# A change to a kernel

A Trainium2 kernel in Tile. Each change is traced through the code before it is run; then its result is given, and at the end why.

## The inputs

From the reference program:

~~~python
D_MODEL = 2048
BATCH = 1
SEQ = 512
DEPTH = 2
GRID_W = 64
EPS = 1e-6
A_HEADS = 8
A_DK = 128
A_DV = 128
A_CHUNK = 64
CONV_W = 5
B_HEADS = 8
B_KV_HEADS = 2
B_HD = 128
Q_BLOCK = 128
ROPE_THETA = 10000.0
C_WIDTH = 2048
C_GROUPS = 16
C_CHUNK = 128
A_W = A_HEADS * A_DK
B_W = B_HEADS * B_HD
B_KV_W = B_KV_HEADS * B_HD
IN0_SIZES = (A_W, A_W, A_HEADS * A_DV, A_HEADS * A_DV, 4 * A_HEADS, B_W, B_KV_W, B_KV_W, B_W)
kernel_name = "hybrid_deltanet_gqa_gmlp_encoder"
_drawn_inputs = setup_inputs
def setup_inputs(seed: int = 0) -> dict:
    key = jax.random.key(seed)
    ks = jax.random.split(key, 20)
    ne = (DEPTH + 1) // 2
    no = DEPTH // 2
    f32 = jnp.float32
    def nrm(k, shape, scale):
        return jax.random.normal(k, shape, f32) * scale
    in0 = sum(IN0_SIZES)
    x = nrm(ks[0], (BATCH, SEQ, D_MODEL), 1.0)
    norm0_g = 1.0 + nrm(ks[1], (ne, D_MODEL), 0.02)
    w_in0 = nrm(ks[2], (ne, D_MODEL, in0), D_MODEL ** -0.5)
    conv0_w = nrm(ks[3], (ne, CONV_W, 3 * A_W), CONV_W ** -0.5)
    a_log0 = jnp.log(jax.random.uniform(ks[4], (ne, 2, A_HEADS), f32, 1.0, 16.0))
    dt = jnp.exp(jax.random.uniform(ks[5], (ne, 2, A_HEADS), f32, math.log(1e-3), math.log(1e-1)))
    dt_bias0 = dt + jnp.log(-jnp.expm1(-dt))
    a_onorm_g0 = 1.0 + nrm(ks[6], (ne, A_DV), 0.02)
    b_qnorm_g0 = 1.0 + nrm(ks[7], (ne, B_HD), 0.02)
    b_knorm_g0 = 1.0 + nrm(ks[8], (ne, B_HD), 0.02)
    w_out0 = nrm(ks[9], (ne, A_HEADS * A_DV + B_W, D_MODEL), (A_HEADS * A_DV + B_W) ** -0.5)
    norm1_g = 1.0 + nrm(ks[10], (no, D_MODEL), 0.02)
    w_in1 = nrm(ks[11], (no, D_MODEL, 3 * C_WIDTH), D_MODEL ** -0.5)
    c_ln_g1 = 1.0 + nrm(ks[12], (no, C_WIDTH), 0.02)
    c_ln_b1 = nrm(ks[13], (no, C_WIDTH), 0.02)
    c_ws1 = nrm(ks[14], (no, C_GROUPS, C_CHUNK, C_CHUNK), C_CHUNK ** -0.5)
    c_bs1 = 1.0 + nrm(ks[15], (no, C_GROUPS, C_CHUNK), 0.01)
    w_out1 = nrm(ks[16], (no, C_WIDTH, D_MODEL), C_WIDTH ** -0.5)
    return {"x": x, "norm0_g": norm0_g, "w_in0": w_in0, "conv0_w": conv0_w, "a_log0": a_log0,
            "dt_bias0": dt_bias0, "a_onorm_g0": a_onorm_g0, "b_qnorm_g0": b_qnorm_g0,
            "b_knorm_g0": b_knorm_g0, "w_out0": w_out0, "norm1_g": norm1_g, "w_in1": w_in1,
            "c_ln_g1": c_ln_g1, "c_ln_b1": c_ln_b1, "c_ws1": c_ws1, "c_bs1": c_bs1, "w_out1": w_out1}
def setup_inputs(seed=0):
    import zlib
    import numpy as np
    out = dict(_drawn_inputs(seed))
    spreads = {}
    factors = {'norm0_g': 3.696,
     'a_onorm_g0': 5.965,
     'b_qnorm_g0': 8.0,
     'b_knorm_g0': 8.0,
     'norm1_g': 3.789,
     'c_ln_g1': 8.0,
     'c_ln_b1': 8.0,
     'c_bs1': 8.0}
    for name, (base, spread) in spreads.items():
        noise = np.random.default_rng([zlib.crc32(name.encode()), seed]).standard_normal(out[name].shape)
        drawn = base * np.exp(spread * noise) if base else spread * noise
        out[name] = jnp.asarray(drawn.astype(out[name].dtype))
    for name, factor in factors.items():
        out[name] = (out[name] * factor).astype(out[name].dtype)
    return out
~~~

## The kernel

This version passes the check below. Parts that the changes do not touch are left out, as marked.

~~~python
from contextlib import ExitStack
import concourse.bass as bass
import concourse.tile as tile
from concourse import mybir
from concourse.masks import make_identity
from concourse._compat import with_exitstack
F32 = mybir.dt.float32
F32R = mybir.dt.float32r
AF = mybir.ActivationFunctionType
ALU = mybir.AluOpType
AX = mybir.AxisListType
P = 128
D = 2048
T = 512
NT = T // P
KT = D // P
H = 8
C = 64
NC = T // C
EPS = 1e-6
RSQ = 128.0 ** -0.5
@with_exitstack
def encoder(ctx: ExitStack, tc: tile.TileContext, x, norm0_g, w_in0, conv0_w, a_log0, dt_bias0,
# ... lines 24 to 28 left out
    wi0, wo0, wi1, wo1 = w_in0[0], w_out0[0], w_in1[0], w_out1[0]
    sb = ctx.enter_context(tc.tile_pool(name="sb", bufs=1))
    ps = ctx.enter_context(tc.tile_pool(name="ps", bufs=1, space=bass.MemoryType.PSUM))
    dr = ctx.enter_context(tc.tile_pool(name="dr", bufs=1, space=bass.MemoryType.DRAM))
    n_ = [0]
    def uid(s):
        n_[0] += 1
        return f"{s}_{n_[0]}"
    def big(s, shape, dt=F32):
        return sb.tile(shape, dt, tag="big", bufs=8, name=uid(s))
    def m4(s, shape, dt=F32):
        return sb.tile(shape, dt, tag="m4", bufs=6, name=uid(s))
    def st(s, shape, dt=F32):
        return sb.tile(shape, dt, tag="st", bufs=12, name=uid(s))
    def tiny(s, shape):
        return sb.tile(shape, F32, tag="tiny", bufs=8, name=uid(s))
    def acc(s="acc"):
        return ps.tile([P, 512], F32, tag="acc", bufs=4, name=uid(s))
    def aux(s="aux"):
        return ps.tile([P, 512], F32, tag="aux", bufs=2, name=uid(s))
    def chain(s="chain"):
        return ps.tile([P, 512], F32, tag="chain", bufs=2, name=uid(s))
    def cst(s, shape, dt=F32):
        return sb.tile(shape, dt, tag=s, bufs=1, name=s)
    mm = nc.tensor.matmul
    ident = cst("ident", [P, P])
    make_identity(nc, ident)
    nhalf = cst("nhalf", [P, 16])
    nc.gpsimd.memset(nhalf, -0.5)
    ones = cst("ones", [P, P])
    nc.gpsimd.memset(ones, 1.0)
    def rsqrt(o, i):
        nc.gpsimd.tensor_tensor(o, i, nhalf[: i.shape[0], : i.shape[1]], op=ALU.pow)
    def transpose(o, i, k=P):
        nc.tensor.transpose(out=o, in_=i, identity=ident[:k, :k])
    al_d = dr.tile([3, 16, T], F32, name="al_d")
    kv_d = dr.tile([T, 2, 1024], F32, name="kv_d")
    g1_d = dr.tile([2, H, 4, C, C], F32, name="g1_d")
    g2_d = dr.tile([2, H, 4, C, C], F32, name="g2_d")
    u_d = dr.tile([P, 2, C * C], F32, name="u_d")
    e_d = dr.tile([3, P, 1024], F32, name="e_d")
    o_d = dr.tile([2, T, 1024], F32, name="o_d")
    ag_d = dr.tile([T, 1024], F32, name="ag_d")
    bg_d = dr.tile([H, P, T], F32, name="bg_d")
    bq_d = dr.tile([T, 1024], F32, name="bq_d")
# ... lines 74 to 79 stand in the diff
        def add(self, gen, par=False, first=False):
            self.todo.insert(0 if first else len(self.todo), [gen, 0, par])
        def active(self):
            n = 1
            while n < min(self.width, len(self.todo)) and self.todo[n][2] and self.todo[n - 1][2]:
                n += 1
            return self.todo[:n]
        def busy(self):
            return any(z[1] <= 1 for z in self.active())
        def run(self, budget, w=1.0):
            for z in self.active():
                z[1] -= w
            self.credit = min(self.credit + budget, 1.0)
            while self.credit > 0:
                z = next((z for z in self.active() if z[1] < 0.35), None)
                if z is None:
                    self.credit = min(self.credit, 0.0)
                    return
                try:
                    c = next(z[0])
                except StopIteration:
                    self.todo.remove(z)
                    continue
                if c < 0:
                    z[1] = -c
                else:
                    self.credit -= c
        def drain(self):
            while self.todo:
                self.run(1.0)
# ... lines 110 to 116 stand in the diff
    def stored(key, wait=4):
        pend.append([wait, None, key, None])
    def tick(w=1.0):
        for z in pend:
            z[0] -= w
        while pend and pend[0][0] < 0.35:
            _, dst, src, eng = pend.pop(0)
            if dst is None:
                done.add(src)
            else:
                eng.dma_start(dst, src)
    def sub(w, dve):
        dve *= w
        tick(w)
        if front.busy() and back.busy():
            f = 0.75 if ("scan", 1) in done else 0.35 if len(front.todo) <= 4 else 0.45 if "W" in done else 0.55
            front.run(f * dve, w)
            back.run((1.0 - f) * dve, w)
        else:
# ... lines 136 to 141 stand in the diff
    group("A2", wi0, 3776, 352)
    for nm, c0 in (("K0", 1024), ("K1", 1536), ("Q0", 0), ("Q1", 512)):
        group(nm, wi0, c0, 512, True)
    cols_of = {"V0": (2048, 512, True), "V1": (2560, 512, True), "A0": (3072, 352, False), "A1": (3424, 352, False),
               "BQ0": (4128, 512, False), "BQ1": (4640, 512, False), "BKV": (5152, 512, False)}
    ORD = "V0 BQ0 V1 BQ1 BKV A0 A1".split()
    for nm in ORD:
        group(nm, wi0, *cols_of[nm])
    for nm, c0 in (("BG0", 5664), ("BG1", 6176)):
# ... lines 151 to 195 stand in the diff
        def part(i, b):
            last = i == i0 + KT - 1
            if tail is None or b < 3:
                part_(i, b, banks[b], slice(0, n))
                if last:
                    evac(b, banks[b])
                return
            for c, bank in ((0, banks[3]), (256, half)):
                part_(i, b, bank, slice(c, c + 256))
                if last:
                    tail(b, bank[:, 0:256], c)
        def part_(i, b, bank, cs):
            hi, lo = splits[i]
            ah, al = act(i - i0)
            f, l = i == i0, i == i0 + KT - 1
            s = slice(b * P, (b + 1) * P)
            pt = bank[:, :cs.stop - cs.start]
            if tr:
                mm(pt, lhsT=hi[:, s], rhs=ah, start=f, stop=False)
                mm(pt, lhsT=hi[:, s], rhs=al, start=False, stop=False)
                mm(pt, lhsT=lo[:, s], rhs=ah, start=False, stop=l)
            else:
                mm(pt, lhsT=ah[:, s], rhs=hi[:, cs], start=f, stop=False)
                mm(pt, lhsT=ah[:, s], rhs=lo[:, cs], start=False, stop=False)
                mm(pt, lhsT=al[:, s], rhs=hi[:, cs], start=False, stop=l)
        tl = LOOK + 1 if tail is not None else 0
        for i in range(i0, i0 + KT - tl):
            for z in range(LOOK + 1 if i else 1):
                split(i + z)
            if late is not None and i == i0 + 10:
                late()
            if func is not None and i == i0 + 12:
                warm(func)
            for b in range(4):
                if first is not None and (b == 2 or i == 0 and b == 1):
                    next(first, None)
                part(i, b)
                sub(n / 512, rate)
            splits.pop(i)
        if tl:
            ks = range(i0 + KT - tl, i0 + KT)
            for i in ks:
                split(i)
            for b in range(4):
# ... lines 240 to 245 stand in the diff
    rows = st("rows", [P, P])
    cvr = st("cvr", [P, P])
    def load_x(c0, n):
        for i in range(2):
            nc.sync.dma_start(xts[i][:, :, c0:c0 + n],
                              x2[i * 256:(i + 1) * 256, c0:c0 + n].rearrange("(t p) c -> p t c", p=P))
    for qi in range(2):
        raws[qi] = sb.tile([P, 2, 512], F32, tag="raw", bufs=3, name=uid("raw"))
    def load_half(k):
        _, w, c0, n, _ = groups[0]
        nc.scalar.dma_start(raws[k // 2][:, k % 2, :n], w[k * P:(k + 1) * P, c0:c0 + n])
    nc.scalar.dma_start(rows[0:16], norm0_g[0].rearrange("(k p) -> k p", p=P))
# ... lines 258 to 260 left out
    warm(AF.Silu)
    load_x(512, 256)
    load_raw(2)
    load_x(768, 256)
    load_x(1024, 512)
    load_x(1536, 512)
    nc.gpsimd.dma_start(rows[16:32], norm1_g[0].rearrange("(k p) -> k p", p=P))
    nc.gpsimd.dma_start(rows[32:48], c_bs1[0])
    nc.gpsimd.dma_start(rows[48:49], a_onorm_g0[0:1, :])
    nc.gpsimd.dma_start(cvr[0:120], conv0_w[0].rearrange("j (b p) -> (j b) p", p=P))
    cols = cst("cols", [P, 33])
# ... lines 272 to 277 stand in the diff
        pt = chain("xk") if k % 2 else aux("xk")
        for t in range(NT):
            transpose(pt[:, t * P:(t + 1) * P], xts[t // 2][:, t % 2, k * P:(k + 1) * P])
        g = gcol[:, k:k + 1]
        hi = hT_h[k // 8][:, k % 8, :]
        nc.scalar.activation(hi, pt, AF.Copy, scale=g)
        nc.vector.scalar_tensor_tensor(hT_l[k // 8][:, k % 8, :], pt, g, hi.bitcast(F32), ALU.mult, ALU.subtract)
    def x_sq(q, t):
        jk = m4("jk", [P, 512])
        nc.scalar.activation(jk, xts[t // 2][:, t % 2, q * 512:(q + 1) * 512], AF.Square, accum_out=ssx[:, t, q:q + 1])
    def busy_pe(n):
        pt = aux("idle")
        for _ in range(n):
            mm(pt[:, 0:P], lhsT=ones, rhs=ones, start=True, stop=True)
    AHEAD = 2
    busy_pe(5)
    pc = chain("pc")
    transpose(pc[:, 0:16], rows[0:16, :], 16)
    nc.vector.tensor_copy(gcol, pc[:, 0:16])
    busy_pe(2)
    split(0)
    x_turn(0)
    busy_pe(4)
    def start():
        x_turn(1)
        split(1)
        yield
        x_sq(0, 0)
        for k in range(1, KT):
            if k + AHEAD - 1 < KT:
                x_turn(k + AHEAD - 1)
            x_sq(k // 4, k % 4)
            if k < KT - 1:
# ... lines 311 to 317 stand in the diff
        transpose(pcol[:, 128:248], cvr[0:120, :], 120)
        nc.vector.tensor_copy(cols, pcol[:, 16:49])
        nc.vector.tensor_copy(taps, pcol[:, 128:248])
        yield
    def norm_row():
        dg = st("dg0", [P, NT, P])
        for t in range(NT):
            nc.vector.tensor_scalar(dg[:, t, :], ident, rs0[:, t:t + 1], None, ALU.mult)
        yield -3
        pt = aux()
        for t in range(NT):
            mm(pt[:, t * P:(t + 1) * P], lhsT=ones, rhs=dg[:, t, :], start=True, stop=True)
        nc.scalar.copy(rs0B, pt)
        yield 0.5
    def act_in(hs, ls):
        def f(k):
            return hs[k // 8][:, k % 8, :], ls[k // 8][:, k % 8, :]
        return f
    act0 = act_in(hT_h, hT_l)
    al_ps = []
    def evac_ag(c0, n):
        def f(t, pt):
            na = min(n, 1024 - c0)
            s = st("ag", [P, 352])
            nc.scalar.activation(s[:, :na], pt[:, :na], AF.Silu, scale=rs0[:, t:t + 1])
            spill(ag_d[t * P:(t + 1) * P, c0:c0 + na], s[:, :na])
            if n > na:
                if not al_ps:
                    al_ps.append(st("al", [P, NT, 64]))
                    nc.gpsimd.memset(al_ps[0], 0.0)
                nc.vector.tensor_scalar(al_ps[0][:, t, :].rearrange("p (g z) -> p g z", g=2)[:, :, 0:16],
                                        pt[:, na:na + 32].rearrange("p (g z) -> p g z", g=2), rs0[:, t:t + 1], None,
                                        ALU.mult)
# ... lines 351 to 357 left out
        nc.scalar.activation(v, s, AF.Copy, scale=tp(2))
# ... lines 359 to 369 left out
    def sumsq(src, h, z):
        nc.scalar.activation(z.rearrange("p (c e i) -> p c e i", e=2, i=C), src, AF.Square)
        yield -3
        pt = aux("ssq")
        for t in range(NT):
            transpose(pt[:, t * P:(t + 1) * P], z[:, t * P:(t + 1) * P])
        nc.vector.tensor_reduce(sstat[:, h, :], pt.rearrange("p (t d) -> p t d", t=NT), AX.X, ALU.add)
        yield 0.6
    def spill_nat(src4, j, h):
        yield -3
        pt = aux()
        for t in range(NT):
            transpose(pt[:, t * P:(t + 1) * P], src4(t))
        s = st("nat", [P, NT, P])
        nc.scalar.copy(s, pt.rearrange("p (t d) -> p t d", t=NT))
        yield -5
        nc.sync.dma_start(kv_d[:, j, h * P:(h + 1) * P].rearrange("(t p) d -> p t d", p=P), s)
    def force(key):
        n = 0
        while key not in done:
            n += 1
            assert n < 3000, key
            tick()
# ... lines 393 to 398 stand in the diff
    def conv_gen(kind, g, b, s):
        h = g * 4 + b
        yield from conv_gen_(kind, g, b, s)
        done.add((kind, h))
    def conv_gen_(kind, g, b, s):
        h = g * 4 + b
        if kind == "v":
            yield from conv_silu("v", 16 + h, s, s)
            yield from spill_nat(lambda t: s[:, t * P:(t + 1) * P], 1, h)
            return
        kv = kqT[g][:, b].rearrange("p (c e) i -> p c e i", e=4)
        dst = kv[:, :, 1:3, :] if kind == "k" else kv[:, :, 0::3, :]
        yield from conv_silu(kind, (8 if kind == "k" else 0) + h, s, dst)
        if kind == "q":
            yield from sumsq(dst, h, s)
        else:
            flat = kqT[g][:, b].rearrange("p c i -> p (c i)")
            yield from spill_nat(lambda t: flat[:, t * 256 + 64:t * 256 + 192], 0, h)
    def evac_conv(kind, g):
        def f(b, pt):
            s = st("cs", [P, T])
            nc.vector.tensor_mul(s, pt, rs0B)
            front.add(conv_gen(kind, g, b, s), True)
        return f
    def evac_bg(g):
        def f(b, pt):
            s = st("bg", [P, T])
            nc.vector.tensor_mul(s, pt, rs0B)
            spill(bg_d[g * 4 + b], s)
# ... lines 428 to 435 left out
    def batch():
# ... lines 437 to 446 left out
        pt = aux()
        for t in range(NT):
            transpose(pt[0:64, t * P:(t + 1) * P], al_ps[0][:, t, :])
        al = st("alr", [64, T])
# ... lines 451 to 464 left out
        for d in range(2):
            for e in range(2):
                q = d * 64 + e * 32
                src = al_d[:, d * 8:d * 8 + 8, :].rearrange("j h (c f) -> j h c f", f=P)[:, :, :, e * C:(e + 1) * C]
# ... lines 469 to 471 left out
        gam, eg, egl, c1, c3 = (bsA[:, i, :] for i in range(8, 13))
        e_, r_, s_, s2, p_, sp = (bsB[:, i, :] for i in range(2, 8))
# ... lines 474 to 476 left out
        nc.scalar.activation(e_, e_, AF.Exp, scale=-1.0)
# ... lines 478 to 512 left out
        for z, (r0, k0) in enumerate(blks):
# ... lines 514 to 523 left out
        for dq, _, _ in dqs:
# ... lines 525 to 527 left out
        for z, (r0, k0) in enumerate(blks):
# ... lines 529 to 593 left out
        for i, (src, _, _) in enumerate(tabs):
# ... lines 595 to 598 left out
        pt = aux()
# ... lines 600 to 604 left out
        for dst, src in ((um[f, h0, h0], W[f, 2]), (um[f, h1, h1], M[f, 1]), (um[b, h0, h0], M[b, 0]),
                         (um[b, h1, h1], W[b, 1])):
            nc.gpsimd.dma_start(dst, src)
        for i, (_, dst, sw) in enumerate(tabs):
# ... lines 609 to 621 left out
        at = [((slice(k0, k0 + B), slice(r0, r0 + B)), (slice(r0, r0 + B), slice(k0, k0 + B))) for r0, k0 in blks]
# ... lines 623 to 649 left out
    def merge(d, eb, dst):
        yield -4
        for w in (1, 0, 2):
            src = e_d[w, d * 64:d * 64 + 64, :].rearrange("q x -> (q x)").rearrange("(g p i) -> p g i", p=P, i=32)
# ... lines 654 to 656 left out
        src = eb[1]
        for w in range(2):
# ... lines 659 to 668 left out
            src = z
# ... lines 670 to 696 left out
    def scan():
# ... lines 698 to 709 left out
        def load(it):
            if it >= len(steps):
                return
            g, s = steps[it]
            cf, cb, rf, rb = halves(s)
            ta = TA[it % 2]
            kv = m4("kv", [P, 2, 512])
            for d, c, r in ((0, cf, rf), (1, cb, rb)):
                for w in range(2):
                    nc.sync.dma_start(ta[r, w, :, r], uv[d, c % 2, c // 2, w][:, g * 4:g * 4 + 4, :])
                nc.sync.dma_start(kv[r], kv_d[c * C:(c + 1) * C, :, g * 512:(g + 1) * 512])
            slab[it] = (ta, kv, st("ob", [P, 4, P]))
        def s1(it, b):
# ... lines 723 to 729 left out
            R = wk[:, 0, :]
# ... lines 731 to 751 left out
        def s3(it, b, pt, wk):
# ... lines 753 to 818 left out
        def f(t, pt):
            z = st("bq", [P, 512])
            nc.scalar.activation(z, pt, AF.Copy, scale=rs0[:, t:t + 1])
            spill(bq_d[t * P:(t + 1) * P, g * 512:(g + 1) * 512], z)
        return f
    def evac_bkv(t, pt):
# ... lines 825 to 827 left out
        vh = kTV[0][:, 2, t * 256:(t + 1) * 256]
# ... lines 829 to 857 left out
    def rope(i):
        w, _ = heads[i]
        tb = att[0]
# ... lines 861 to 914 left out
    def attention():
        N = H * NT
# ... lines 917 to 949 left out
        def turn(i):
            m, t = divmod(i, 2)
            p, _ = items.pop(i)
            if t == 0:
                pts[m] = [m4("pT", [P, NT, 256], F32R) for _ in range(2)]
            pp = aux("at")
            for k in range(NT):
                transpose(pp[:, k * P:(k + 1) * P], p[:, k * P:(k + 1) * P])
            pv = pp.rearrange("p (k q) -> p k q", k=NT)
            hi = pts[m][0][:, :, t * P:(t + 1) * P]
# ... lines 960 to 980 left out
        at = {}
# ... lines 982 to 996 left out
    def yb_in():
# ... lines 998 to 1001 left out
        def load():
            nonlocal ready
            while ready < H and ("yb", ready) in done:
                nc.sync.dma_start(yo[:, ready, :], yb_d[ready])
                nc.sync.dma_start(sg[:, ready, :], bg_d[ready])
                ready += 1
# ... lines 1008 to 1026 left out
    def ya_out(g):
# ... lines 1028 to 1031 left out
        def load(t):
            if t < NT:
                ld[t] = [st(z, [P, 4, P]) for z in ("of", "ob2", "ag2")]
                for z, src in zip(ld[t], (o_d[0], o_d[1], ag_d)):
                    nc.sync.dma_start(z, src[t * P:(t + 1) * P, gs].rearrange("p (h d) -> p h d", h=4))
        load(0)
        yield -8
        for t in range(NT):
# ... lines 1040 to 1052 left out
            r2 = tiny("ro2", [P, 4])
            rsqrt(r2, r)
            yield -2
            nc.vector.tensor_tensor(ag, ag, r2.unsqueeze(2).to_broadcast([P, 4, P]), op=ALU.mult)
# ... lines 1057 to 1061 left out
            pv = pt.rearrange("p (a t) -> p a t", a=4)
            hi = yaT[g][:, 0, :, ts]
            nc.scalar.activation(hi, pv, AF.Copy, scale=cols[:, 32:33])
            yield -1
            nc.vector.scalar_tensor_tensor(yaT[g][:, 1, :, ts], pv, cols[:, 32:33], hi.bitcast(F32), ALU.mult, ALU.subtract)
            yield 0.6
        done.add(("ya", g))
    proj("A2", act0, evac_ag(704, 352), start())
    front.add(norm_row())
# ... lines 1071 to 1076 stand in the diff
    proj("Q1", act0, evac_conv("q", 1))
    front.add(gram_q(), True)
    evs = {"V0": evac_conv("v", 0), "V1": evac_conv("v", 1), "A0": evac_ag(0, 352), "A1": evac_ag(352, 352),
           "BQ0": evac_bq(0), "BQ1": evac_bq(1), "BKV": evac_bkv}
    for nm in ORD:
        if nm == "BKV":
            force(("T", 0))
            force(("T", 1))
            force("A2")
        proj(nm, act0, evs[nm])
        stored(nm)
        if nm == "BKV":
            front.add(keys(), True)
    proj("BG0", act0, evac_bg(0))
# ... lines 1091 to 1097 stand in the diff
            force(("ya", k // 4))
            return yaT[k // 4][:, 0, k % 4, :], yaT[k // 4][:, 1, k % 4, :]
        force(("ybT", k - 8))
# ... lines 1101 to 1107 stand in the diff
                nc.sync.dma_start(xr[t], x2[t * P:(t + 1) * P, js])
        def evac(t, pt):
# ... lines 1110 to 1280 stand in the diff
                spill(out2[t * P:(t + 1) * P, js], xr[t])
            else:
                nc.sync.dma_start(out2[t * P:(t + 1) * P, js], xr[t])
        def tail(t, pt, c):
            z = xr[t][:, c:c + 256]
# ... lines 1286 to 1292 stand in the diff
        "w_out0", "norm1_g", "w_in1", "c_ln_g1", "c_ln_b1", "c_ws1", "c_bs1", "w_out1"]
_OUTS = [((1, 512, 2048), "float32")]
def _rope_tables():
    import numpy as np
    t = np.arange(T)
    nf = P // 4
    inv = np.float32(10000.0) ** (-np.arange(nf, dtype=np.float32) / np.float32(nf))
# ... lines 1300 to 1304 left out
def kernel(**inputs):
# ... lines 1306 to 1308 left out
    from concourse import mybir as _mybir
    from concourse.bass_utils import run_bass_kernel_spmd as _run
# ... lines 1311 to 1313 left out
    for name, a in [(n, inputs[n]) for n in _INS] + [("cos_t", cos), ("sin_t", sin)]:
        a = _np.ascontiguousarray(a)
        arrays[f"in_{name}_dram"] = a
        args.append(nc.dram_tensor(f"in_{name}_dram", a.shape, _mybir.dt.from_np(a.dtype), kind="ExternalInput").ap())
    for i, (shape, dtype) in enumerate(_OUTS):
        dt = _mybir.dt.from_np(_np.dtype(dtype))
        args.append(nc.dram_tensor(f"out_{i}_dram", shape, dt, kind="ExternalOutput").ap())
# ... lines 1321 to 1326 left out
~~~

## The check

Each version is built for the chip and then run in the instruction-level simulator with its race detector on. The run must end, and the outputs must be finite and agree with the reference within bounds. A version can fail by a data race, a semaphore race, a deadlock, NaN or inf, wrong values, a read of memory that it has not written, or a refusal by the build. The simulator fills memory that was never written with NaN and refuses most reads of bytes that still belong to an earlier tile. Tile gives a tile its slot at its first write; tiles of one tag take their slots in the order in which the code first writes them, while other ready work may be reordered; a deadlock over slots is found when the kernel is built.

## Change 1, to the kernel above

~~~diff
--- before.py
+++ after.py
@@ -74,6 +74,11 @@
     bk_d = dr.tile([T, 256], F32, name="bk_d")
     yb_d = dr.tile([H, P, T], F32, name="yb_d")
     x1_d = dr.tile([T, D], F32, name="x1_d")
+    v_d = dr.tile([KT, P, NT, P], F32, name="v_d")
+    z_d = dr.tile([KT, P, T], F32, name="z_d")
+    HK = D // 2
+    tv_d = {q: dr.tile([HK, 1024], F32, name=f"tv{q}_d") for q in ("T1", "T2", "T3", "T4")}
+    tg_d = {q: dr.tile([HK, 2048], F32, name=f"tg{q}_d") for q in ("T1", "T2", "T3", "T4")}
     class Lane:
         def __init__(self, width):
             self.todo, self.credit, self.width = [], 0.0, width
@@ -110,7 +115,7 @@
     RATE = 0.42
     RATES = {'V0': 0.44, 'K1': 0.36, 'BG0': 0.44, 'BQ0': 0.46, 'A1': 0.4, 'Q1': 0.38, 'K0': 0.38}
     ST = [1, 4, 6, 9, 11, 14]
-    front, back, side = Lane(2), Lane(4), Lane(1)
+    front, back, side, mem = Lane(2), Lane(4), Lane(1), Lane(1)
     done, pend = set(), []
     def spill(dst, src, wait=4, eng=None):
         pend.append([wait, dst, src, eng or nc.sync])
@@ -136,6 +141,7 @@
             front.run(dve, w)
             back.run(dve, w)
         side.run(1.0, w)
+        mem.run(1.0, w)
     groups = []
     def group(name, w, c0, n, tr=False):
         groups.append((name, w, c0, n, tr))
@@ -151,45 +157,67 @@
         group(nm, wi0, c0, 512, True)
     for j in range(4):
         group(f"O{j}", wo0, j * 512, 512)
-    for j in range(4):
-        group(f"VV{j}", wi1, 2048 + j * 512, 512)
-    for j in range(4):
-        group(f"GG{j}", wi1, 4096 + j * 512, 512)
-        group(f"UU{j}", wi1, j * 512, 512)
+    FAST = ("P1", "P2", "P6", "N5", "P7", "Q4", "N3")
+    fasts = [("VV", j) for j in range(2)] + [("GU", j) for j in range(4)]
+    def quarters(kind, j):
+        c1, c2, t = (2048, 3072, tv_d) if kind == "VV" else (4096, 0, tg_d)
+        up, dn = slice(0, HK), slice(HK, D)
+        c = lambda c0: slice(c0 + j * 512, c0 + j * 512 + 512)
+        z = {q: t[q][:, j * 512:j * 512 + 512] for q in t}
+        z["B11"], z["B12"], z["B21"], z["B22"] = wi1[up, c(c1)], wi1[up, c(c2)], wi1[dn, c(c1)], wi1[dn, c(c2)]
+        return [z[q] for q in ("B11", "B21", "T2", "T1", "T3", "T4", "B22")]
+    slabs = [(g[1][q * 256:(q + 1) * 256, g[2]:g[2] + g[3]], g[3]) for g in groups for q in range(KT // 2)]
+    F0 = len(slabs)
+    slabs += [(z[q * 256:(q + 1) * 256, :], 512) for f in fasts for z in quarters(*f) for q in range(4)]
+    F1 = len(slabs)
     for j in range(4):
         group(f"R{j}", wo1, j * 512, 512)
-    slabs = [(gi, q) for gi in range(len(groups)) for q in range(KT // 2)]
+    slabs += [(g[1][q * 256:(q + 1) * 256, g[2]:g[2] + g[3]], g[3]) for g in groups[-4:] for q in range(KT // 2)]
     raws, splits = {}, {}
     LOOK = 2
+    ex_, wx_ = [], []
+    def ex(i):
+        if not ex_:
+            ex_.append(big("ex", [P, 8, 512]))
+        return ex_[0][:, i, :]
     def load_raw(qi):
         if qi >= len(slabs) or qi in raws:
             return
-        gi, q = slabs[qi]
-        _, w, c0, n, _ = groups[gi]
-        raw = sb.tile([P, 2, 512], F32, tag="raw", bufs=3, name=uid("raw"))
-        nc.sync.dma_start(raw[:, :, :n], w[q * 256:(q + 1) * 256, c0:c0 + n].rearrange("(a p) c -> p a c", p=P))
+        src, n = slabs[qi]
+        if F0 <= qi < F1 and (qi - F0) % 4 == 3:
+            ex(0)
+            raw = ex_[0][:, 0:2, :]
+        else:
+            raw = sb.tile([P, 2, 512], F32, tag="raw", bufs=3, name=uid("raw"))
+        nc.sync.dma_start(raw[:, :, :n], src.rearrange("(a p) c -> p a c", p=P))
         raws[qi] = raw
     def split(i):
         if i >= 2 * len(slabs) or i in splits:
             return
         qi, a = divmod(i, 2)
-        n = groups[slabs[qi][0]][3]
+        n = slabs[qi][1]
         raw = raws[qi]
-        hi = sb.tile([P, 512], F32R, tag="whi", bufs=LOOK + 1, name=uid("whi"))
-        lo = sb.tile([P, 512], F32R, tag="wlo", bufs=LOOK + 1, name=uid("wlo"))
+        if F0 <= qi < F1 and (i - 2 * F0) % 4 == 3:
+            if not wx_:
+                wx_.extend(st("wx", [P, 512], F32R) for _ in range(2))
+            hi, lo = wx_
+        else:
+            hi = sb.tile([P, 512], F32R, tag="whi", bufs=LOOK + 1, name=uid("whi"))
+            lo = sb.tile([P, 512], F32R, tag="wlo", bufs=LOOK + 1, name=uid("wlo"))
         nc.scalar.copy(hi[:, :n], raw[:, a, :n])
         nc.vector.tensor_sub(lo[:, :n], raw[:, a, :n], hi[:, :n].bitcast(F32))
         splits[i] = (hi, lo)
         if a == 0:
             load_raw(qi + 2)
+            if F0 + 3 <= qi + 3 < F1:
+                load_raw(qi + 3)
     pos = [0]
     wrm = cst("wrm", [P, 1])
     def warm(func):
         nc.scalar.activation(wrm, nhalf[:, 0:1], func)
     def proj(name, act, evac, first=None, late=None, func=None, tail=None):
         i0 = pos[0]
-        nm, _, _, n, tr = groups[i0 // KT]
-        assert nm == name, (nm, name)
+        _, _, _, n, tr = next(g for g in groups if g[0] == name)
         banks = [acc() for _ in range(4)]
         half = chain() if tail is not None else None
         rate = RATES.get(name, RATE) if i0 < 14 * KT else 0.45
@@ -240,6 +268,65 @@
                 for i in ks:
                     part(i, b)
         pos[0] = i0 + KT
+    def fast(f, ops, evac, late=None, warms={}):
+        i0 = pos[0]
+        assert i0 == 2 * F0 + 56 * fasts.index(f)
+        A, Bk, Cc = ([acc() for _ in range(2)], [acc() for _ in range(2)], [chain() for _ in range(2)])
+        home = {"P1": A, "P2": Bk, "P6": A, "N5": Cc, "P7": A, "Q4": Bk, "N3": Cc}
+        todo = []
+        for i in range(i0, i0 + 56):
+            o, k = FAST[(i - i0) // 8], (i - i0) % 8
+            for z in range(LOOK + 2):
+                if z < LOOK + 1 or i + z >= 2 * F0 + 3 and i + z < 2 * F1:
+                    split(i + z)
+            if k == 4 and o in warms:
+                warm(warms[o])
+            if k == 0 and o == "N3" and late is not None:
+                late()
+            hi, lo = splits[i]
+            a = ops(o, k)
+            for tb in range(2):
+                pt = home[o][tb]
+                ah, al = (a[:, w, tb * P:(tb + 1) * P] for w in range(2))
+                mm(pt, lhsT=ah, rhs=hi, start=k == 0 and o in ("P1", "P2", "N5", "Q4"), stop=False)
+                mm(pt, lhsT=ah, rhs=lo, start=False, stop=False)
+                mm(pt, lhsT=al, rhs=hi, start=False, stop=k == 7)
+                if tb == 0 and todo:
+                    evac(*todo.pop(0))
+                sub(1.0, 0.27)
+            splits.pop(i)
+            if k == 7:
+                todo.append((o, home[o]))
+        for z in todo:
+            evac(*z)
+        pos[0] = i0 + 56
+    def sums():
+        rows = [(t, n, c1, c2, q) for t, n, c1, c2 in ((tv_d, 1024, 2048, 3072), (tg_d, 2048, 4096, 0)) for q in range(8)]
+        def move(i, o, src, add):
+            t, n, c1, c2, q = rows[i]
+            rs = slice(q * P, (q + 1) * P)
+            if src in t:
+                s_ = t[src][rs, :]
+            else:
+                r0 = q * P + (HK if src[1] == "2" else 0)
+                c0 = c2 if src[2] == "2" else c1
+                s_ = wi1[r0:r0 + P, c0:c0 + n]
+            if add:
+                nc.gpsimd.dma_start(t[o][rs, :], s_, accum_op=ALU.add)
+            else:
+                nc.gpsimd.dma_start(t[o][rs, :], s_)
+            return n / 1024.0
+        STEPS = ((("T3", "B12", 0), ("T1", "B11", 0)), (("T3", "B22", 1), ("T1", "B12", 1)), (("T2", "T3", 0),),
+                 (("T2", "B11", 1),), (("T4", "T2", 0),), (("T4", "B21", 1),))
+        for n in range(len(rows) + len(STEPS) - 1):
+            if n == SUMS_STOP:
+                yield from until("A2")
+            for d, todo in enumerate(STEPS):
+                if 0 <= n - d < len(rows):
+                    for z in todo:
+                        yield -5.0 * move(n - d, *z)
+        done.add("sums")
+    SUMS_STOP = 8
     hT_h = [big("hTh", [P, 8, T], F32R) for _ in range(2)]
     hT_l = [big("hTl", [P, 8, T], F32R) for _ in range(2)]
     xts = [big("xt", [P, 2, D]) for _ in range(2)]
@@ -272,6 +359,8 @@
     taps = cst("taps", [P, 120])
     gcol = cst("gcol", [P, 16])
     ssx = cst("ssx", [P, NT, 4])
+    sc1 = cst("sc1", [P, NT])
+    ep1 = cst("ep1", [P, NT])
     rs0 = cst("rs0", [P, NT])
     rs0B = cst("rs0B", [P, T])
     def x_turn(k):
@@ -311,7 +400,11 @@
                 yield
         nc.vector.tensor_reduce(rs0, ssx, AX.X, ALU.add)
         nc.vector.tensor_scalar(rs0, rs0, 1.0 / D, EPS, ALU.mult, ALU.add)
+        nc.vector.tensor_scalar(sc1, rs0, 1.0 - EPS, None, ALU.add)
         rsqrt(rs0, rs0)
+        rsqrt(sc1, sc1)
+        nc.vector.tensor_tensor(ep1, sc1, sc1, op=ALU.mult)
+        nc.vector.tensor_scalar(ep1, ep1, EPS, None, ALU.mult)
         yield
         pcol = aux()
         transpose(pcol[:, 0:49], rows[0:49, :], 49)
@@ -393,6 +486,7 @@
             front.run(1.0)
             back.run(1.0)
             side.run(1.0)
+            mem.run(1.0)
     def until(*keys):
         while not all(k in done for k in keys):
             yield -1
@@ -1071,6 +1165,7 @@
     for g in range(2):
         kqT[g] = big("kqT", [P, 4, 16, C])
     back.add(batch(), True)
+    mem.add(sums())
     proj("K0", act0, evac_conv("k", 0))
     proj("K1", act0, evac_conv("k", 1))
     proj("Q0", act0, evac_conv("q", 0))
@@ -1091,7 +1186,6 @@
     proj("BG1", act0, evac_bg(1))
     stored("BG")
     front.add(yb_in())
-    h1_h, h1_l = [], []
     ss1 = cst("ss1", [P, NT, 4])
     def act_y(k):
         if k < 8:
@@ -1101,7 +1195,7 @@
         return ybT[0][:, k - 8, :], ybT[1][:, k - 8, :]
     def out0_group(j):
         js = slice(j * 512, (j + 1) * 512)
-        xr = []
+        xr, xs = [], []
         def load():
             for t in range(NT):
                 xr.append(st("xr", [P, 512]))
@@ -1110,171 +1204,307 @@
             z = xr[t]
             nc.vector.tensor_add(z, pt, z)
             spill(x1_d[t * P:(t + 1) * P, js], z)
+            xs.append(st("xs", [P, 512]))
+            nc.scalar.activation(xs[t], z, AF.Copy, scale=sc1[:, t:t + 1])
             jk = st("jk", [P, 512])
-            nc.scalar.activation(jk, z, AF.Square, accum_out=ss1[:, t, j:j + 1])
+            nc.scalar.activation(jk, xs[t], AF.Square, accum_out=ss1[:, t, j:j + 1])
         proj(f"O{j}", act_y, evac, late=load)
-        front.add(h1_turn(j, xr))
-    def h1_turn(j, xr):
+        front.add(h1_turn(j, xs))
+    opd = {}
+    def op(nm, p):
+        if nm not in opd:
+            opd[nm] = big("op" + nm, [P, 8, 2, 256], F32R)
+        return opd[nm][:, p]
+    def halves2(nm, p, src):
+        z = op(nm, p)
+        nc.scalar.copy(z[:, 0], src)
+        nc.vector.tensor_sub(z[:, 1], src, z[:, 0].bitcast(F32))
+    hup, hdn = [], {}
+    def h1_turn(j, xs):
         yield -2
+        if not hup:
+            hup.append(big("hup", [P, 8, T]))
         for a in range(4):
             k = j * 4 + a
-            if k % 8 == 0:
-                h1_h.append(big("h1h", [P, 8, T], F32R))
-                h1_l.append(big("h1l", [P, 8, T], F32R))
             pt = aux()
             for t in range(NT):
-                transpose(pt[:, t * P:(t + 1) * P], xr[t][:, a * P:(a + 1) * P])
-            hi = h1_h[k // 8][:, k % 8, :]
-            g1 = cols[:, k:k + 1]
-            nc.scalar.activation(hi, pt, AF.Copy, scale=g1)
-            nc.vector.scalar_tensor_tensor(h1_l[k // 8][:, k % 8, :], pt, g1, hi.bitcast(F32), ALU.mult, ALU.subtract)
-            yield 0.6
+                transpose(pt[:, t * P:(t + 1) * P], xs[t][:, a * P:(a + 1) * P])
+            if j < 2:
+                h = hup[0][:, k, :]
+            else:
+                if a % 2 == 0:
+                    hdn[k - 8] = m4("hdn", [P, 2, T])
+                h = hdn[k - 8 - a % 2][:, a % 2, :]
+            nc.scalar.activation(h, pt, AF.Copy, scale=cols[:, k:k + 1])
+            yield -1
+            if j < 2:
+                halves2("A11", k, h[:, 0:256])
+                yield 0.5
+                s = st("s3", [P, 256])
+                nc.vector.tensor_sub(s, h[:, 0:256], h[:, 256:512])
+                halves2("S3", k, s)
+                done.add(("A11", k))
+                done.add(("S3", k))
+                yield 0.9
+            else:
+                halves2("A12", k - 8, h[:, 0:256])
+                done.add(("A12", k - 8))
+                yield 0.5
+        if j == 3:
+            yield from until("O3")
+            yield from mixes()
+    def mixes():
+        def both(p):
+            h = hdn[p - p % 2][:, p % 2, :]
+            return hup[0][:, p, 0:256], hup[0][:, p, 256:512], h[:, 0:256], h[:, 256:512]
+        def mix(p, n):
+            a11, a21, a12, a22 = both(p)
+            s = m4("mix", [P, 4, 256])
+            nc.vector.tensor_sub(s[:, 0], a21, a22)
+            nc.vector.tensor_sub(s[:, 1], s[:, 0], a11)
+            return s
+        for p in range(8):
+            s = mix(p, 2)
+            yield 0.8
+            halves2("S2", p, s[:, 1])
+            done.add(("S2", p))
+            yield 0.5
+        for p in range(8):
+            s = mix(p, 3)
+            yield 0.8
+            halves2("Sa", p, s[:, 0])
+            done.add(("Sa", p))
+            yield 0.5
+        for p in range(8):
+            halves2("A22", p, both(p)[3])
+            done.add(("A22", p))
+            yield 0.5
+        for p in range(8):
+            s = mix(p, 3)
+            nc.vector.tensor_add(s[:, 2], both(p)[2], s[:, 1])
+            yield 1.2
+            halves2("S4", p, s[:, 2])
+            done.add(("S4", p))
+            yield 0.5
     for j in range(4):
         out0_group(j)
+    done.add("O3")
     rs1 = cst("rs1", [P, NT])
     sm = tiny("sm", [P, NT])
     nc.vector.tensor_reduce(sm, ss1, AX.X, ALU.add)
-    nc.vector.tensor_scalar(sm, sm, 1.0 / D, EPS, ALU.mult, ALU.add)
+    nc.vector.scalar_tensor_tensor(sm, sm, 1.0 / D, ep1, ALU.mult, ALU.add)
     rsqrt(rs1, sm)
-    act1 = act_in(h1_h, h1_l)
+    USES = {"P1": "A11", "P2": "A12", "P6": "S2", "N5": "Sa", "P7": "S3", "Q4": "A22", "N3": "S4"}
+    def act1(o, p):
+        force((USES[o], p))
+        return op(USES[o], p)
     bst = sb.tile([P, 120], F32, tag="taps", bufs=1, name="bst")[:, 0:96].rearrange("p (t j s) -> p t j s", t=NT, j=4)
-    vt = []
-    def evac_v1(j):
-        def f(t, pt):
-            if not vt:
-                vt.extend(big("vt", [P, 2, D]) for _ in range(2))
-            z = vt[t // 2][:, t % 2, j * 512:(j + 1) * 512]
-            nc.scalar.activation(z, pt, AF.Gelu, scale=rs1[:, t:t + 1])
-            front.add(stats(z, t, j))
+    v_ready = [0]
+    mv = cst("mv1", [P, 4, NT])
+    def combine(take):
+        t = {}
+        def keep(nm, banks):
+            t[nm] = [st("pp", [P, 512]) for _ in range(2)]
+            for z, pt in zip(t[nm], banks):
+                nc.scalar.copy(z, pt)
+        def out(c, banks, nm, f):
+            for tb in range(2):
+                take(c, tb, banks[tb], t[nm][tb], f)
+        def f(o, banks):
+            if o == "P1":
+                keep("X", banks)
+            elif o == "P2":
+                out("11", banks, "X", ALU.add)
+            elif o == "P6":
+                keep("U2", banks)
+            elif o == "N5":
+                t["N5"] = banks
+            elif o == "P7":
+                keep("U3", banks)
+                out("22", t["N5"], "U3", ALU.subtract)
+            elif o == "Q4":
+                out("21", banks, "U3", ALU.add)
+            else:
+                out("12", banks, "U2", ALU.subtract)
         return f
+    def take_v(j):
+        def take(c, tb, pt, y, f):
+            z = st("v1", [P, 512])
+            nc.vector.tensor_tensor(z, pt, y, op=f)
+            t = tb + 2 * (c[0] == "2")
+            g = j + 2 * (c[1] == "2")
+            nc.scalar.activation(z, z, AF.Gelu, scale=rs1[:, t:t + 1])
+            front.add(stats(z, t, g))
+            spill(v_d[g * 4:g * 4 + 4, :, t, :].rearrange("g p c -> p g c"), z.rearrange("p (g c) -> p g c", g=4))
+        return take
     def stats(z, t, j):
         nc.vector.bn_stats(bst[:, t, j, :], z)
+        v_ready[0] += 1
         yield 0.6
-    for j in range(4):
-        proj(f"VV{j}", act1, evac_v1(j), func=AF.Gelu if j == 0 else None)
+    nb = cst("nb1", [P, NT])
     def layer_norm1():
-        lg = [[m4("lg", [P, 1024]) for _ in range(2)] for _ in range(2)]
-        for i, src in enumerate((c_ln_g1, c_ln_b1)):
-            for hf in range(2):
-                nc.gpsimd.dma_start(lg[i][hf], src[0:1, hf * 1024:(hf + 1) * 1024].to_broadcast([P, 1024]))
+        while v_ready[0] < 16:
+            yield -1
         for t in range(NT):
-            mv = tiny("mv", [P, 4])
-            nc.vector.bn_aggr(mv[:, 0:2], bst[:, t].rearrange("p a b -> p (a b)"))
-            nc.vector.tensor_scalar(mv[:, 2:3], mv[:, 1:2], EPS, None, ALU.add)
-            rsqrt(mv[:, 3:4], mv[:, 2:3])
-            yield 1.0
-            for hf in range(2):
-                z = vt[t // 2][:, t % 2, hf * 1024:(hf + 1) * 1024]
-                nc.vector.tensor_scalar(z, z, mv[:, 0:1], mv[:, 3:4], ALU.subtract, ALU.mult)
-                yield 0.6
-                nc.vector.tensor_mul(z, z, lg[0][hf])
-                yield 1.1
-                nc.vector.tensor_add(z, z, lg[1][hf])
-                yield 1.1
+            nc.vector.bn_aggr(mv[:, 0:2, t], bst[:, t].rearrange("p a b -> p (a b)"))
+        nc.vector.tensor_scalar(mv[:, 2, :], mv[:, 1, :], EPS, None, ALU.add)
+        rsqrt(mv[:, 3, :], mv[:, 2, :])
+        done.add("ln")
+        yield 1.0
+    def take_gu(sgs, us):
+        def take(c, tb, pt, y, f):
+            dst = us if c[1] == "2" else sgs
+            h = c[0] == "2"
+            if h not in dst:
+                dst[h] = m4("gu", [P, 2, 512])
+            z = dst[h][:, tb, :]
+            nc.vector.tensor_tensor(z, pt, y, op=f)
+            t = tb + 2 * h
+            nc.scalar.activation(z, z, AF.Gelu if c[1] == "2" else AF.Silu, scale=rs1[:, t:t + 1])
+        return take
+    for j in range(2):
+        fast(("VV", j), act1, combine(take_v(j)), warms={"P1": AF.Gelu} if j == 0 else {})
+    stored("v1")
     front.add(layer_norm1())
-    zT = [None, None]
-    def gate_evac(sgs):
-        def f(t, pt):
-            if t % 2 == 0:
-                sgs.append(m4("sg1", [P, 2, 512]))
-            nc.scalar.activation(sgs[t // 2][:, t % 2, :], pt, AF.Silu, scale=rs1[:, t:t + 1])
-        return f
-    def u_evac(us):
-        def f(t, pt):
-            if t % 2 == 0:
-                us.append(m4("u1", [P, 2, 512]))
-            nc.scalar.activation(us[t // 2][:, t % 2, :], pt, AF.Gelu, scale=rs1[:, t:t + 1])
-        return f
+    z_h, z_l, zs = [], [], {}
+    def z_home(k):
+        if k in zs:
+            return zs[k]
+        if k < 2:
+            if 0 not in zs:
+                z = [m4("z01", [P, 2, T], F32R) for _ in range(2)]
+                zs[0], zs[1] = ((y[:, 0, :], y[:, 1, :]) for y in z)
+        else:
+            i, j = divmod(k - 2, 8)
+            while len(z_h) <= i:
+                z_h.append(big("zh", [P, 8, T], F32R))
+                z_l.append(big("zl", [P, 8, T], F32R))
+            zs[k] = z_h[i][:, j, :], z_l[i][:, j, :]
+        return zs[k]
+    def z_split(k, src):
+        hi, lo = z_home(k)
+        nc.scalar.copy(hi, src)
+        nc.vector.tensor_sub(lo, src, hi.bitcast(F32))
+        done.add(("zs", k))
     def spatial(j, us, sgs):
-        ws = st("ws", [P, 4, P])
-        nc.gpsimd.dma_start(ws, c_ws1[0, j * 4:(j + 1) * 4].rearrange("g t s -> t g s"))
+        yield from until("v1", "ln")
+        g4 = lambda z: z.rearrange("p (a t) -> p a t", a=4)
+        lg = [st("lg", [P, 512]) for _ in range(2)]
+        for z, src in zip(lg, (c_ln_g1, c_ln_b1)):
+            nc.gpsimd.dma_start(z, src[0:1, j * 512:(j + 1) * 512].to_broadcast([P, 512]))
+        ws = g4(ex(4))
+        nc.sync.dma_start(ws, c_ws1[0, j * 4:(j + 1) * 4].rearrange("g t s -> t g s"))
+        def v_load(a):
+            z = g4(ex(5 + a % 2))
+            nc.sync.dma_start(z, v_d[j * 4 + a])
+            return z
+        def v_norm(a):
+            for n in range(NT):
+                nc.vector.tensor_scalar(vr[:, n, :], vr[:, n, :], mv[:, 0, n:n + 1], mv[:, 3, n:n + 1],
+                                        ALU.subtract, ALU.mult)
+            yield 0.9
+            for z, f in zip(lg, (ALU.mult, ALU.add)):
+                nc.vector.tensor_tensor(vr, vr, z[:, a * P:(a + 1) * P].unsqueeze(1).to_broadcast([P, NT, P]), op=f)
+                yield 0.7
+        def v_split():
+            vh, vl = st("vh", [P, 512], F32R), st("vl", [P, 512], F32R)
+            nc.scalar.copy(g4(vh), vr)
+            nc.vector.tensor_sub(g4(vl), vr, g4(vh).bitcast(F32))
+            return vh, vl
+        vr = v_load(0)
         for i in range(2):
             nc.vector.tensor_mul(us[i], us[i], sgs[i])
             yield 1.1
-        yield 1.0
+        yield -4
         pw = aux("pw")
         for a in range(4):
             transpose(pw[:, a * P:(a + 1) * P], ws[:, a, :])
-        wh = st("wh", [P, 4, P], F32R)
-        wl = st("wl", [P, 4, P], F32R)
-        pv = pw.rearrange("p (a t) -> p a t", a=4)
-        nc.scalar.copy(wh, pv)
-        nc.vector.tensor_sub(wl, pv, wh.bitcast(F32))
+        wh = st("wh", [P, 512], F32R)
+        wl = st("wl", [P, 512], F32R)
+        nc.scalar.copy(wh, pw)
+        nc.vector.tensor_sub(wl, pw, wh.bitcast(F32))
+        wh, wl = g4(wh), g4(wl)
         yield 0.6
-        vhl = {}
-        def v_split(a):
-            g = j * 4 + a
-            cs = slice(g * P, (g + 1) * P)
-            vh = st("vh", [P, NT, P], F32R)
-            vl = st("vl", [P, NT, P], F32R)
-            for i in range(2):
-                nc.scalar.copy(vh[:, 2 * i:2 * i + 2, :], vt[i][:, :, cs])
-                nc.vector.tensor_sub(vl[:, 2 * i:2 * i + 2, :], vt[i][:, :, cs],
-                                     vh[:, 2 * i:2 * i + 2, :].bitcast(F32))
-            vhl[a] = (vh.rearrange("p n c -> p (n c)"), vl.rearrange("p n c -> p (n c)"))
         def z_out(a):
             g = j * 4 + a
-            if g % 8 == 0:
-                zT[g // 8] = big("zT", [P, 8, T])
             pz = aux("pz")
             for t in range(NT):
                 transpose(pz[:, t * P:(t + 1) * P], us[t // 2][:, t % 2, a * P:(a + 1) * P])
-            nc.scalar.copy(zT[g // 8][:, g % 8, :], pz)
-        v_split(0)
+            if j == 3:
+                z_split(g, pz)
+            else:
+                zo = ex(7)
+                nc.scalar.copy(zo, pz)
+                spill(z_d[g], zo, 2)
+                stored(("z", g), 2)
+        yield from v_norm(0)
+        nxt = v_split()
+        vr = v_load(1)
         yield 0.7
         yield -2
         for a in range(4):
             g = j * 4 + a
-            vh2, vl2 = vhl.pop(a)
+            vh2, vl2 = nxt
             sp = aux("sp")
             mm(sp, lhsT=wh[:, a, :], rhs=vh2, start=True, stop=False)
             mm(sp, lhsT=wh[:, a, :], rhs=vl2, start=False, stop=False)
             mm(sp, lhsT=wl[:, a, :], rhs=vh2, start=False, stop=True)
+            if a < 3:
+                yield from v_norm(a + 1)
             for i in range(2):
                 z = us[i][:, :, a * P:(a + 1) * P]
                 nc.vector.scalar_tensor_tensor(z, sp[:, i * 256:(i + 1) * 256].rearrange("p (n c) -> p n c", n=2),
                                                cols[:, 16 + g:17 + g], z, ALU.add, ALU.mult)
+            yield 1.0
             if a < 3:
-                v_split(a + 1)
-            yield 1.3
+                nxt = v_split()
+                if a < 2:
+                    vr = v_load(a + 2)
+            yield 0.7
+            yield -2
             z_out(a)
             yield 0.1
-        done.add(("z", j))
-    z_h, z_l, zs = [], [], {}
-    def z_split(k):
-        if k < 2:
-            z = m4("z01", [P, 2, T], F32R)
-            zs[k] = z[:, 0, :], z[:, 1, :]
-        else:
-            i, j = divmod(k - 2, 8)
-            if j == 0:
-                z_h.append(big("zh", [P, 8, T], F32R))
-                z_l.append(big("zl", [P, 8, T], F32R))
-            zs[k] = z_h[i][:, j, :], z_l[i][:, j, :]
-        hi, lo = zs[k]
-        src = zT[k // 8][:, k % 8, :]
-        nc.scalar.copy(hi, src)
-        nc.vector.tensor_sub(lo, src, hi.bitcast(F32))
-        done.add(("zs", k))
+            yield -2
+    zld = {}
+    def z_load(k):
+        if k < 12 and k not in zld:
+            zld[k] = st("zl", [P, T])
+            nc.sync.dma_start(zld[k], z_d[k])
+    def z_first():
+        for k in range(2):
+            force(("z", k))
+            z_load(k)
+    def z_firsts():
+        for k in range(2):
+            z_split(k, zld.pop(k))
     def z_splits():
-        for k in range(2, KT):
-            yield from until(("z", k // 4))
-            z_split(k)
+        z_load(2)
+        z_load(3)
+        for k in range(2, 12):
+            yield from until(("z", k))
+            z_load(k)
+            z_split(k, zld.pop(k))
+            if k + 2 < 12:
+                yield from until(("z", k + 2))
+                z_load(k + 2)
             yield 0.6
     for j in range(4):
-        sgs, us = [], []
-        proj(f"GG{j}", act1, gate_evac(sgs), func=AF.Silu)
-        proj(f"UU{j}", act1, u_evac(us), func=AF.Gelu, late=(lambda: (z_split(0), z_split(1))) if j == 3 else None)
+        sgs, us = {}, {}
+        fast(("GU", j), act1, combine(take_gu(sgs, us)), late=z_first if j == 3 else None,
+             warms={"P2": AF.Silu, "P7": AF.Gelu, "Q4": AF.Silu, "N3": AF.Gelu})
         front.add(spatial(j, us, sgs))
+    z_firsts()
     back.add(z_splits())
     def actz(k):
         force(("zs", k))
         return zs[k]
     def out_group(j):
         js = slice(j * 512, (j + 1) * 512)
-        xr = [st("xo", [P, 512]) for _ in range(NT)]
-        for t in range(NT):
-            nc.sync.dma_start(xr[t], x1_d[t * P:(t + 1) * P, js])
+        xr = []
+        def load():
+            for t in range(NT):
+                xr.append(st("xo", [P, 512]))
+                nc.sync.dma_start(xr[t], x1_d[t * P:(t + 1) * P, js])
         def evac(t, pt):
             nc.vector.tensor_add(xr[t], pt, xr[t])
             if j < 3:
@@ -1286,7 +1516,7 @@
             nc.vector.tensor_add(z, pt, z)
             eng = nc.scalar if c else nc.sync
             eng.dma_start(out2[t * P:(t + 1) * P, j * 512 + c:j * 512 + c + 256], z)
-        proj(f"R{j}", actz, evac, tail=tail if j == 3 else None)
+        proj(f"R{j}", actz, evac, late=load, tail=tail if j == 3 else None)
     for j in range(4):
         out_group(j)
 _INS = ["x", "norm0_g", "w_in0", "conv0_w", "a_log0", "dt_bias0", "a_onorm_g0", "b_qnorm_g0", "b_knorm_g0",
~~~

### Trace

1. The diff, hunk by hunk.
 - DRAM: `v_d`, `z_d`, four `tv_d` and four `tg_d` tensors added.
 - Lanes: a fourth lane `mem`, run in `sub` and `force`.
 - Weights: groups VV, GG, UU become `fasts`, six runs of 56 k-steps; slabs hold sources; every fourth fast slab goes to `ex(0)`, tag `big`; every fourth fast split goes to `wx`, tag `st`.
 - `fast`: four `acc` banks, two `chain` banks. `sums`: gpsimd DMAs, some with `accum_op`.
 - Constants: `sc1`, `ep1` added and written in `start`.
 - `out0_group`/`h1_turn`: scaled copy `xs`; `hup` (`big`), `hdn` (`m4`), seven `op` tiles (`big`), `mix` (`m4`).
 - Then `combine`, `take_v`, `take_gu`, `spatial` through DRAM and `ex`, the z path, and `out_group` loading late.

2. Does the seven-product algebra give the right result? The DMA sums are T3 = B12+B22, T1 = B11+B12, T2 = T3+B11, T4 = T2+B21. `mix` gives s0 = A21−A22 (Sa) and s1 = s0−A11 (S2); S4 is A12+S2 and S3 is A11−A21. With P1 = A11·B11, P2 = A12·B21, P6 = S2·T2, P7 = S3·T3, N5 = Sa·T1, Q4 = A22·T4, N3 = S4·B22, this is Winograd's form with column half 2 and k half 2 negated. C11 = P1+P2, C21 = (P1+P6+P7)+Q4, C22 = N5−(P1+P6+P7), C12 = N5+N3−(P1+P6). `combine` forms exactly these. The list in `quarters`, B11 B21 T2 T1 T3 T4 B22, lines up with `FAST`. The values agree.

3. PSUM in `fast`: is a partial sum overwritten or read at the wrong time? P1 starts bank A, and on the chip P6 and P7 add with `start=False`. P1's `keep` is called at P2, k=0, before P6; P6's at N5, before P7. N5 starts `Cc`; `out("22", ...)` is called at Q4, k=0, before N3 writes the same banks. The Trainium skill's PSUM page says a matmul without `first_mm` adds where the bit is set and that VectorE or ScalarE accesses leave the bits alone. Each accumulator has a whole bank, so no other group's start clears it. Four `acc` and two `chain` fit their bufs, and Tile orders the reads.

4. `sums`: does T2 copy T3 before T3 is complete? At trip n, step d handles row n−d; T3's copy is d=0, its add d=1, T2's copy d=2. The code order is right row by row, and the accesses overlap in a tracked DRAM tile. An accumulating DMA is issued from gpsimd, which the skill's DMA page requires. Nothing fails here.

5. Scale: `sc1` receives mean+EPS+1−EPS, then its −½ power; `ep1` is EPS·sc1². `rs1` is then the −½ power of mean((sc1·x)²)+EPS·sc1², so the scaled rows give the original normalisation. Both are written in `start` before their first read.

6. Now the slots of tag `big`. `big` has `bufs=8`, and the diff does not alter that line. Which tiles of that tag must live together in the new middle section? First, `op(nm, p)` creates one `big` for each name: A11, S3, A12, S2, Sa, A22, S4. `USES` names all seven, and `act1` reads each of them in all six `fast` calls. None can be released before the last `fast`. That makes seven.

7. Eighth: `ex_`, one tile, created by `ex(0)` in `load_raw`. When is it first written? In O3, at i = i0+14, z = 2, `split(i0+16)` is `split(2*F0)`, with a = 0 and qi = F0. It calls `load_raw(F0+2)` and, as `F0 + 3 <= qi + 3`, `load_raw(F0+3)`. There (qi−F0)%4 is 3, so the DMA writes `ex_[0][:, 0:2, :]`. The tile is used again for every fourth slab and in `spatial`, so it too lives past the last `fast`.

8. Ninth: `hup`, first written in `h1_turn(0)`. Its readers are `both(p)` in all of `mixes`, including the S4 loop, whose `mix(p, 3)` reads `a21` and `a11` for p = 0..7. Its last reader is therefore p = 7 of the S4 loop.

9. Trip by trip, in first-write order. `act_y` keeps `yaT[0]`, `yaT[1]`, `ybT[0]`, `ybT[1]` through O3. With hup, A11, S3 (j=0) and A12 (j=2), that is eight. `ex` at i0+14 takes the slot of `yaT[0]`, last read at i0+3 of O3. `mixes` waits for `until("O3")`; S2, Sa and A22 then take the other three activation slots. Live now: hup, A11, S3, A12, ex, S2, Sa, A22, which fills all eight. `halves2("S4", 0, ...)` asks for a ninth.

10. Could other ready work finish reading `hup` first, freeing that slot? The reads for p ≥ 1 are VectorE work that writes `mix` tiles, tag `m4`, `bufs=6`. `hdn[0]`, `hdn[2]`, `hdn[4]`, `hdn[6]` hold four, leaving two. mix 0 takes one of those; it is held until its `halves2("S4", ...)`, which needs the S4 slot. mix 1 is written after `halves2("S4", 0, ...)`, and under `tc.manual_schedule()` VectorE issues its instructions in the order in which the kernel wrote them, so mix 1 waits behind it. Reordering stops there, and `hup` keeps readers for p = 1..7.

11. Could an operand be released instead? A11's next readers are the P1 matmuls of every `fast`, down to `("GU", 3)`. N3 of the first `fast` needs S4, through `force(("S4", p))`, so the later runs cannot finish before S4 exists. `ex` cannot go either. The cycle is closed: S4's first write waits for `hup`, `hup` for mixes 1..7, and those, behind the `tensor_sub` of `halves2("S4", 0, ...)` on VectorE, for S4's write.

12. Remaining places, briefly. `spatial` sends v and z through DRAM with `until("v1", "ln")` and `stored` keys, in tracked tiles. `zh`/`zl` need four `big` slots only after operands are released. The added constants are a few hundred bytes per partition. None of these comes before step 9.

13. Forecast: the algebra, the PSUM groups and the DRAM sums hold. The slot count does not: nine `big` tiles with overlapping lives share eight slots, and the written order on VectorE prevents reordering from resolving it. This holds on every schedule and shows while the build allocates slots, so a deadlock is expected first.

Verdict before the run: it deadlocks (chance of passing: 6 in 100).

### Result

The version deadlocked.

~~~text
DeadlockException: Deadlock detected!
Tile opS4_1722_10094 (needed by I-10095, InstTensorCopy from kernel.py::1220) is waiting for a slot of tag 'big' of pool 'sb' (bufs=8); all of that tag's slots are held by ex_1588_9422, hup_1411_8417, opA11_1413_8427, opA12_1544_9155, opA22_1701_9965, opS2_1630_9609, opS3_1417_8439, opSa_1676_9846.
Tile raw_1731_10129 (needed by I-10130, InstDMACopy from kernel.py::192) is waiting for a slot of tag 'raw' of pool 'sb' (bufs=3); all of that tag's slots are held by raw_1709_10017, raw_1717_10068, raw_1725_10101.
If the tiles on a line above must be live at the same time, raise bufs= for their tag or give some of them another tag.
  line 1551, in kernel: with _tile.TileContext(nc) as tc:
~~~

## Why change 1 failed

Another version passed the same check. Against the failing version (the hunks that bear on the fault; 3 others are left out):

~~~diff
--- before.py
+++ after.py
@@ -169,7 +169,7 @@
     slabs = [(g[1][q * 256:(q + 1) * 256, g[2]:g[2] + g[3]], g[3]) for g in groups for q in range(KT // 2)]
     F0 = len(slabs)
     slabs += [(z[q * 256:(q + 1) * 256, :], 512) for f in fasts for z in quarters(*f) for q in range(4)]
-    F1 = len(slabs)
+    FR, F1 = F0 + 28, len(slabs)
     for j in range(4):
         group(f"R{j}", wo1, j * 512, 512)
     slabs += [(g[1][q * 256:(q + 1) * 256, g[2]:g[2] + g[3]], g[3]) for g in groups[-4:] for q in range(KT // 2)]
@@ -184,7 +184,7 @@
         if qi >= len(slabs) or qi in raws:
             return
         src, n = slabs[qi]
-        if F0 <= qi < F1 and (qi - F0) % 4 == 3:
+        if FR <= qi < F1 and (qi - FR) % 4 == 3:
             ex(0)
             raw = ex_[0][:, 0:2, :]
         else:
@@ -209,7 +209,7 @@
         splits[i] = (hi, lo)
         if a == 0:
             load_raw(qi + 2)
-            if F0 + 3 <= qi + 3 < F1:
+            if FR + 3 <= qi + 3 < F1:
                 load_raw(qi + 3)
     pos = [0]
     wrm = cst("wrm", [P, 1])
~~~

The rule comes from the message: a tile waits for a slot while "all of that tag's slots are held". Tag `big` keeps `bufs=8`. Seven `op` tiles are read in every `fast`, so they stay to the last one. `hup` stays until the S4 loop's last `mix(p, 3)`, because `both(p)` returns its halves.

`ex` is the ninth tile. In O3, `split(2*F0)` reaches `load_raw(qi + 3)`, and the slab with `(qi - F0) % 4 == 3` writes `ex_[0]`. That is before `opS4`'s first write. The holders named are ex, hup, A11, A12, A22, S2, S3 and Sa; `opS4` waits. `hup` is not free then, and the operands and `ex` serve later products. The `raw` wait is likely a knock-on.

`FR = F0 + 28`, the `FR` test in `load_raw` and the `FR + 3` test in `split` keep the first `fast`'s weight slabs out of `ex`. Its first load now comes from `split(2*FR)`, called late in N3 of the first `fast`, after S4 has its slot. It can take `hup`'s slot once the mixes end. This cures the cycle: eight live tiles, then one replaces another.

On a chip. The build stops while the instructions are being ordered, so no program exists and nothing reaches a chip.

The trace in hindsight. The forecast was right. Steps 6 to 9 decided it: seven operands, `ex` and `hup` make nine, and the eight holders in the message match.

Step 12 is false where it says "a few hundred bytes per partition". `sc1`, `ep1` and `nb1` hold 16 bytes each and `mv1` 64, 112 before padding. It is also too broad on z: at `j == 3`, `z_out` calls `z_split` and nothing goes to `z_d`; and v is spilled by `take_v`, `spatial` only loads it. Step 8 goes too far with "all of `mixes`": the A22 loop uses only `both(p)[3]`, a half of `hdn`, so it does not read `hup`; the last reader it names is right.

Step 9's yaT and ybT slots rest on left-out lines. The message lists waits only on `big` and `raw`. The trace did not foresee the `raw` wait. The result does not test the algebra, PSUM or DRAM steps.

To carry over. When a change prefetches into a long-lived tile of a shared tag, list every tile of that tag alive at its first write and at each later first write, and compare the count with `bufs`.
